# A change to a kernel

A Trainium2 kernel in raw Bass. Each change is traced through the code before it is run; then its result is given, and at the end why.

## The inputs

From the reference program:

~~~python
D_MODEL = 1024
BATCH = 1
SEQ = 256
DEPTH = 2
DEC_BATCH = 8
DEC_SEQ = 8
PAST_LEN = 2048
PAGE_SIZE = 128
N_META = 16
SSD_EXPAND = 2
D_INNER = SSD_EXPAND * D_MODEL
HEAD_DIM = 64
N_HEADS = D_INNER // HEAD_DIM
N_GROUPS = 4
D_STATE = 128
CONV_K = 4
CONV_DIM = D_INNER + 2 * N_GROUPS * D_STATE
CHUNK = 128
POOL_WINDOWS = (2, 4, 8, 16)
N_POOL_GROUPS = 4
POOL_DIM = D_MODEL
POOL_GROUP_DIM = POOL_DIM // N_POOL_GROUPS
MAX_WIN = 16
D_FF = ((8 * D_MODEL // 3 + 127) // 128) * 128
IN_COLS = D_INNER + CONV_DIM + N_HEADS + POOL_DIM + 2 * D_MODEL
EPS = 1e-6
kernel_name = 'hybrid_ssd_pool_macaron_decode_step'
~~~

The reference program's inputs, by name, type and shape:

~~~text
x_prompt: float32 [1, 256, 1024]
x_sample: float32 [8, 8, 1024]
state_ssm: float32 [2, 8, 32, 64, 128]
state_conv: float32 [2, 8, 3, 3072]
state_pool: float32 [2, 8, 15, 1024]
meta_tokens: float32 [16, 1024]
ln_ffn1_pre: float32 [2, 1024]
ln_ffn1_post: float32 [2, 1024]
ffn1_w_in: float32 [2, 1024, 5632]
ffn1_w_out: float32 [2, 2816, 1024]
ln_mix_pre: float32 [2, 1024]
ln_mix_post: float32 [2, 1024]
w_in: float32 [2, 1024, 8224]
conv_w: float32 [2, 4, 3072]
conv_b: float32 [2, 3072]
dt_bias: float32 [2, 32]
a_log: float32 [2, 32]
d_skip: float32 [2, 32]
ssd_norm: float32 [2, 2048]
w_ssd_branch: float32 [2, 2048, 1024]
pool_w: float32 [2, 4, 256, 256]
pool_scale: float32 [2, 1024]
w_pool_branch: float32 [2, 1024, 1024]
w_out: float32 [2, 1024, 1024]
ln_ffn2_pre: float32 [2, 1024]
ln_ffn2_post: float32 [2, 1024]
ffn2_w_in: float32 [2, 1024, 5632]
ffn2_w_out: float32 [2, 2816, 1024]
~~~

## The kernel

This version passes the check below. Parts that the changes do not touch are left out, as marked.

~~~python
from contextlib import ExitStack
import concourse.bass as bass
from concourse import mybir
from concourse.alu_op_type import AluOpType as ALU
ACT = mybir.ActivationFunctionType
F32 = mybir.dt.float32
F32R = mybir.dt.float32r
P = 128
D_MODEL, D_FF, D_INNER, DEPTH = 1024, 2816, 2048, 2
N_HEADS, HEAD_DIM, N_GROUPS, D_STATE = 32, 64, 4, 128
SEQS, STEPS, N_META, SEQ = 8, 8, 16, 256
CONV_K, MAX_WIN = 4, 16
EPS = 1e-6
KD, KF, KI = D_MODEL // P, D_FF // P, D_INNER // P
SAMPLE = SEQS * STEPS
T = SAMPLE + N_META + SEQ
# ... lines 17 to 19 left out
NXBC = KI + 2 * N_GROUPS
HIST = CONV_K - 1
CSTRIDE = STEPS + HIST
CW = SEQS * CSTRIDE + HIST + N_META + SEQ
CP = SEQS * CSTRIDE
PHIST = MAX_WIN - 1
PSTRIDE = STEPS + PHIST
PW = SEQS * PSTRIDE + PHIST + N_META + SEQ
PP = SEQS * PSTRIDE
CKEEP = HIST * (SEQS + 1)
PKEEP = PHIST * (SEQS + 1)
UT = 8
RING = 4
OUT_UNITS = 3
AHEAD = 2
# ... lines 35 to 48 left out
C_ONE = C_LAT0 + P
C_META = C_ONE + P
C_SEL = C_META + P
C_BLK = C_SEL + N_HEADS
# ... lines 53 to 59 stand in the diff
N_VAL = 2 * KF + KI + 5 * KD
N_GATE = 2 * KF + KI + 2 * KD
N_SQ = 3 * KD + 3 * KD + KI
N_SUM = 3 * (KD - 1)
N_XSUM = 3 * (KD - 2)
N_STAT = 7
N_PBT = 2
ST_F1A, ST_F1B, ST_MA, ST_Y, ST_MB, ST_F2A, ST_F2B = range(N_STAT)
# ... lines 68 to 79 left out
EAB0 = 512 - T
# ... lines 81 to 87 stand in the diff
UNITS = N_M = 0
for _name, (_u, _m) in PHASES.items():
    U0[_name], M0[_name] = UNITS, N_M
    UNITS, N_M = UNITS + _u, N_M + _m
assert N_M == N_G and UNITS % RING == 0 and SEQS == UT
def z_at(t, last):
# ... lines 94 to 99 stand in the diff
XS_BANK, Z_BANK = 1, 0
CB_BANK = [(g + 2) % N_GROUPS for g in range(N_GROUPS)]
U_BANK, GATE_BANK, SB_BANK = 1, 2, 3
SO = SEQS * P + P
DK = 3 * N_HEADS
# ... lines 105 to 108 left out
def rep(ap, n, at):
    v = ap.unsqueeze(at)
    shape = list(v.shape)
    shape[at] = n
    return v.broadcast_to(shape)
def seqs(ap, stride):
    return ap.rearrange("p (b s) -> p b s", s=stride)
def build(nc, x_in, wts, par_in, con_in, own_dram, cst_in, pst_in, ssm_in, y_out, ssm_out, conv_out, pool_out):
    with ExitStack() as ctx:
        def sb(name, shape, dt=F32):
            return ctx.enter_context(nc.sbuf_tensor(name, shape, dt))
        def sem(name):
            return ctx.enter_context(nc.semaphore(name))
        align = 32
        b_at = -(-nc.sbuf_base // align) * align
        bhi = sb("bhi", [P, KF, T], F32R)
        blo = sb("blo", [P, KF, T], F32R)
# ... lines 126 to 128 left out
        ahi = sb("ahi", [P, KD, T], F32R)
        alo = sb("alo", [P, KD, T], F32R)
        wraw = sb("wraw", [P, RING, UT * P])
        whi = sb("whi", [P, RING, UT * P], F32R)
        wlo = sb("wlo", [P, RING, UT * P], F32R)
        fo = sb("fo", [P, KD, T])
        bc = sb("bc", [P, 2 * N_GROUPS, T])
        par = sb("par", [P, DEPTH, NPAR])
        con = sb("con", [P, NCON])
# ... lines 138 to 146 left out
        rpre = sb("rpre", [P, T])
        rpost = sb("rpost", [P, T])
        ta_at = -(-nc.sbuf_base // align) * align
        t_a = sb("t_a", [P, RING, T])
# ... lines 151 to 155 left out
        ea = sb("ea", [P, N_HEADS])
        ss = sb("ss", [P, T], F32R)
        dec = sb("dec", [P, 2 * DK + SEQS * N_HEADS])
        ztile = sb("ztile", [P, P])
        cm = sb("cm", [P, SEQS // 2, 2, 2 * STEPS])
# ... lines 161 to 166 stand in the diff
            def take(self, *shape, rows=P):
                n = 1
                for d in shape:
                    n *= d
                v = self.ap[0:rows, self.at:self.at + n]
                self.at += n
                if len(shape) > 1:
                    names = "abc"[:len(shape)]
                    v = v.rearrange(f"p ({' '.join(names)}) -> p {' '.join(names)}", **dict(zip(names, shape)))
                return v
# ... lines 177 to 180 left out
        pst = c.take(2, P)
        bm = c.take(SEQS, P, rows=SAMPLE)
        c = Carve(flat(sq))
        sp = c.take(6, DK)
# ... lines 185 to 190 stand in the diff
                              for name, at in (("first_lo", ta_at), ("first_hi", tb_at)))
        c = Carve(tail[0][:, :])
        bt = c.take(N_GROUPS, 3, P)
        bcur = c.take(3, P)
# ... lines 195 to 207 left out
        gb = [ctx.enter_context(nc.psum_tensor(f"gb{i}", [P, 512], F32)) for i in range(RING)]
        kb = [ctx.enter_context(nc.psum_tensor(f"kb{i}", [P, 512], F32)) for i in range(4)]
# ... lines 210 to 215 left out
        w_landed = [sem(f"w_landed{i}") for i in range(RING)]
        w_rawfree = sem("w_raw_free")
        w_hi = sem("w_hi_ready")
        w_lo = sem("w_lo_ready")
        w_free = sem("w_free")
        g_full = sem("gemm_bank_full")
        g_out = sem("gemm_bank_evicted")
# ... lines 223 to 235 left out
        xbc_done = sem("xbc_tile_ready")
# ... lines 237 to 241 left out
        a4_done = sem("log_decays_ready")
        cum_full = sem("cumulated_ready")
# ... lines 244 to 277 left out
        cso_free = sem("conv_rows_stored")
# ... lines 279 to 284 stand in the diff
            return (fo, x) if without_meta(L, stat) else (x, fo)
        def tri(c):
            return (C_TRI0 if c == 0 else C_TRI1)
# ... lines 288 to 305 stand in the diff
        @block.gpsimd
        def _(pool):
            pool.sem_inc(w_rawfree, RING)
            def lo(u, s):
                pool.wait_ge(w_hi, u + 1)
                pool.tensor_tensor(wlo[:, s, :], wraw[:, s, :], whi[:, s, :].bitcast(F32), ALU.subtract).then_inc(w_lo, 1)
                pool.wait_ge(w_lo, u + 1)
                pool.sem_inc(w_rawfree, 1)
            def ahead(L, u):
                lo(L * UNITS + u + AHEAD, (u + AHEAD) % RING)
            def run(L, u0, u1):
                n = (u1 - u0) // RING
                with pool.Fori(0, n) as i:
                    for s in range(RING):
                        lo(L * UNITS + u0 + AHEAD + RING * i + s, (u0 + AHEAD + s) % RING)
                for u in range(u0 + n * RING, u1):
                    ahead(L, u)
            def causal(L, g):
# ... lines 324 to 327 left out
                pool.tensor_tensor(late, late, rep(cc(C_TRI1), 2, 1), ALU.mult).then_inc(cb_causal, 1)
            def sum_x(L, u, n, s0):
# ... lines 330 to 332 left out
                for k in range(1, KD - 1):
# ... lines 334 to 336 left out
                    else:
# ... lines 338 to 344 stand in the diff
                pool.wait_ge(st_landed, 16 * (L * KI + t) + 16)
                pool.wait_ge(so_free, 16 * (L * KI + t) + 16)
# ... lines 347 to 353 stand in the diff
                sum_x(L, 0, 0, 0)
                if L == 0:
                    pool.wait_ge(s_con, 16)
                    pool.tensor_copy(maskr[:, :], cc(C_TRI1, 2 * P))
# ... lines 358 to 364 stand in the diff
                    for j in range(TILES_PER_GROUP):
# ... lines 366 to 372 stand in the diff
        def _(act):
            act.sem_inc(xbc_done, 1)
# ... lines 375 to 379 left out
            def split(u, slot):
                act.wait_ge(w_free, u + 1)
                act.activation(whi[:, slot, :], wraw[:, slot, :], ACT.Copy).then_inc(w_hi, 1)
            def ahead(L, phase, n, step=0):
                slot = slot_of(phase, n + AHEAD)
                u = L * UNITS + step + (U0[phase] + n + AHEAD)
# ... lines 386 to 391 stand in the diff
                scale = (4.0 if e else 1.0) / (D_INNER if n == ST_Y else D_MODEL)
                act.activation(rtok[:, 0, :], kb[1][:, 0:3], ACT.Sqrt, bias=eps[:, e:e + 1], scale=scale).then_inc(sd_done, 1)
            def fourth_unit(L, phase, full):
                n = 1 + AHEAD
                u, slot = L * UNITS + U0[phase] + n, slot_of(phase, n)
                act.wait_ge(w_landed[slot], L * (UNITS // RING * 16) + (U0[phase] + n - slot) * (16 // RING) + 16)
                act.wait_ge(g_full, full)
                act.activation(whi[:, slot, :], wraw[:, slot, :], ACT.Copy).then_inc(w_hi, 1)
# ... lines 400 to 465 left out
            def head_weights(L, t):
                rows = slice(0, 2 * N_HEADS)
# ... lines 468 to 477 left out
            def group_c_apart(L, g):
                act.wait_ge(consts, 1)
                act.wait_ge(xbc_done, L * NXBC + N_GROUPS + g + 2)
# ... lines 481 to 484 left out
            def first_chunk_state(L, t):
                act.wait_ge(cs_full, L * KI + t + 1)
                act.activation(pst[:, 0, :], kb[3][:, 0:P], ACT.Copy).then_inc(c0_done, 1)
            def evict_ys(L, t):
                act.wait_ge(ys_full, L * KI + t + 1)
                act.activation(ysb[:, :], kb[2][:, 0:P], ACT.Copy).then_inc(ys_done, 1)
            def store_rows(L, c, n):
                act.wait_ge(cso_done, L * NXBC + c + n)
# ... lines 493 to 513 stand in the diff
                act.wait_ge(val_in, L * N_VAL + V_Y + t + 1)
                act.activation(bhi[:, t, :], zb, ACT.Copy, scale=par[:, L, bass.ds(G_SSD + t, 1)]).then_inc(hi_done, 1)
# ... lines 516 to 538 left out
            for L in range(DEPTH):
# ... lines 540 to 550 left out
                if L:
                    act.wait_ge(cso_free, L * STORES * 16)
# ... lines 553 to 559 stand in the diff
                        act.activation(sp[:, 2, :], sp[:, 1, :], ACT.Exp, scale=-1.0).then_inc(dt_b, 1)
                    if c == 2:
                        act.wait_ge(dt_a, L * 2 + 2)
                        act.activation(sp[:, 4, :], sp[:, 3, :], ACT.Ln).then_inc(dt_b, 1)
                    if c == 2 * N_GROUPS - 2:
                        act.wait_ge(cum_full, L + 1)
                        act.activation(dec[:, :], kb[3][:, 0:2 * DK + SEQS * N_HEADS], ACT.Exp).then_inc(dec_done, 1)
                        evict_bt(L, 2)
                        evict_bt(L, 3)
# ... lines 569 to 574 stand in the diff
                        evict_cb(L, 0)
                        evict_cb(L, 1)
                load_states(L, 0)
                evict_cb(L, 2)
# ... lines 579 to 584 stand in the diff
                with act.Fori(0, N_GROUPS - 1) as g:
# ... lines 586 to 588 left out
                for j in range(TILES_PER_GROUP):
# ... lines 590 to 607 stand in the diff
                        act.dma_start(pool_out[L, :, :, :], pso).then_inc(pso_free, 16)
                        act.wait_ge(g_full, L * N_G + M0["pw"])
                    act.wait_ge(val_in, L * N_VAL + V_U + k + 1)
                    act.activation(first_hi[:, k, :] if k < 2 else bhi[:, k, :], pooled[:, k, :], ACT.Copy).then_inc(hi_done, 1)
                g = 0
                for n, groups in enumerate(PW_UNITS):
                    ahead(L, "pw", n)
                    for m in range(2 * g, 2 * (g + groups)):
                        act.wait_ge(g_full, L * N_G + M0["pw"] + m + 1)
# ... lines 617 to 648 left out
        def _(dve):
# ... lines 650 to 685 left out
            def update_x(L, gain, stat, nxt=None, ahead=0):
                xb, ob = held(L, stat)
                w = width(L, stat)
                apart = stat == ST_MB and without_meta(L, ST_F2A)
# ... lines 690 to 736 left out
            def conv(L, c, m, bank):
                dve.wait_ge(g_full, L * N_G + m + 1)
                dve.wait_ge(cso_done, L * NXBC + c)
                h3 = seqs(xp[:, 0:CP], CSTRIDE)
# ... lines 741 to 823 left out
            for L in range(DEPTH):
# ... lines 825 to 840 left out
                out_tiles(L, "f1o", S_F1)
# ... lines 842 to 855 left out
                def dt_2():
                    dve.wait_ge(dt_b, L * N_PBT + 1)
                    dve.tensor_scalar(sp[:, 3, :], sp[:, 2, :], 1.0, None, ALU.add).then_inc(dt_a, 1)
                    dve.drain()
                    dve.tensor_scalar(sp[:, 5, :], sp[:, 3, :], -1.0, 1e-30, ALU.add, ALU.add)
                    dve.drain()
                    dve.reciprocal(sp[:, 1, :], sp[:, 5, :])
                    dve.drain()
                def dt_3():
                    dve.wait_ge(dt_b, L * N_PBT + 2)
                    dve.tensor_scalar(sp[:, 5, :], sp[:, 4, :], 1e-30, None, ALU.add)
                    dve.drain()
                    dve.tensor_tensor(sp[:, 1, :], sp[:, 1, :], sp[:, 5, :], ALU.mult)
                    dve.drain()
                    dve.tensor_tensor(sp[:, 1, :], sp[:, 1, :], sp[:, 2, :], ALU.mult)
                    dve.drain()
                    dtf = dt[:, :, :].rearrange("p c h -> p (c h)")
# ... lines 873 to 880 stand in the diff
                    dve.tensor_copy(ss[0:64, :], cum[0:64, 0:T])
                    dve.tensor_scalar(ncum[:, :], cum[:, T:T + DK], -1.0, None, ALU.mult)
                    dve.drain()
                    dve.tensor_tensor(ss[32:64, :], cum[32:64, 0:T], ss[32:64, :].bitcast(F32), ALU.subtract).then_inc(ss_done, 1)
                between = {0: dt_1, 1: dt_2, 2: dt_3, N_GROUPS + 1: rows}
                for c in range(2 * N_GROUPS):
# ... lines 887 to 889 left out
                    dve.drain()
# ... lines 891 to 910 left out
                dve.drain()
                dve.wait_ge(s_ph, 16 * (L + 1))
                dve.wait_ge(so_free, 16 * (L + 1) * KI + 16)
# ... lines 914 to 932 stand in the diff
                    for lvl in range(w + 1):
# ... lines 934 to 936 left out
                        dve.drain()
# ... lines 938 to 940 left out
                    dve.drain()
# ... lines 942 to 945 left out
                    dve.scalar_tensor_tensor(o[:, SAMPLE:T], src[:, p0:PW], inv, b[:, p0:PW], ALU.mult, ALU.subtract).then_inc(val_in, 1)
                    if k == 0:
                        inverse(L, ST_Y, rpost, False)
                    if k == KD - 1:
                        dve.wait_ge(cso_free, 16 * STORES * (L + 1))
# ... lines 951 to 957 stand in the diff
                    dve.tensor_tensor(fo[:, k, :], t_a[:, 1, :], t_b[:, 0, :], ALU.mult)
                    dve.drain()
                for k in range(2, KD):
                    dve.wait_ge(hi_done, L * N_HI + H_U + k + 1)
                    dve.tensor_tensor(blo[:, k, :], pooled[:, k, :], bhi[:, k, :].bitcast(F32), ALU.subtract).then_inc(b_done, 1)
                dve.sem_inc(s_hfree, 1)
                for m in range(KD):
                    dve.wait_ge(hi_done, L * N_HI + H_PW + m + 1)
                    dve.scalar_tensor_tensor(blo[:, KD + m, :], gb[m % RING][:, 0:T], par[:, L, G_PS + m:G_PS + m + 1],
                                             bhi[:, KD + m, :].bitcast(F32), ALU.mult, ALU.subtract).then_inc(b_done, 1)
                    dve.drain()
                    dve.sem_inc(g_out, 1)
# ... lines 970 to 992 left out
        def _(pe):
# ... lines 994 to 997 left out
            def unit(L, u, slot, bank, hi, lo, k0, first, last, tiles=UT, w0=0, fresh=True, behind=None, n=T):
                if fresh:
                    pe.wait_ge(w_lo, L * UNITS + u + 1)
                for j in range(tiles):
                    w = slice((w0 + j) * P, (w0 + j + 1) * P)
                    xh, xl = hi[:, k0 + j, 0:n], lo[:, k0 + j, 0:n]
                    ins = pe.matmul(gb[bank][:, 0:n], whi[:, slot, w], xh, start=first and j == 0, stop=False)
                    if fresh and j == 0:
                        ins.then_inc(w_free, 1)
                    pe.matmul(gb[bank][:, 0:n], whi[:, slot, w], xl, start=False, stop=False)
                    ins = pe.matmul(gb[bank][:, 0:n], wlo[:, slot, w], xh, start=False, stop=last and j == tiles - 1)
                    if last and j == tiles - 1:
                        ins.then_inc(g_full, 1)
                    if behind:
                        behind(j)
            def unit_high_first(L, u, slot, bank, m, n=T):
                room(L, m)
                pe.wait_ge(w_hi, L * UNITS + u + 1)
                for j in range(UT):
                    w = slice(j * P, (j + 1) * P)
                    ins = pe.matmul(gb[bank][:, 0:n], whi[:, slot, w], ahi[:, j, 0:n], start=j == 0, stop=False)
                    if j == 0:
                        ins.then_inc(w_free, 1)
                    pe.matmul(gb[bank][:, 0:n], whi[:, slot, w], alo[:, j, 0:n], start=False, stop=False)
                pe.wait_ge(w_lo, L * UNITS + u + 1)
                for j in range(UT):
                    w = slice(j * P, (j + 1) * P)
                    ins = pe.matmul(gb[bank][:, 0:n], wlo[:, slot, w], ahi[:, j, 0:n], start=False, stop=j == UT - 1)
# ... lines 1026 to 1031 stand in the diff
            def keep_busy(n, bank=0):
                for _ in range(n):
                    pe.matmul(gb[bank][:, 0:2 * P], identr[:, :], maskr[:, :], start=True, stop=True)
# ... lines 1035 to 1068 left out
            def first_units(L, phase, a0, h0, n, stat):
# ... lines 1070 to 1072 left out
                for k in range(KD + late):
                    todo = [(s, k - late if s == RING - 1 else k) for s in range(RING)]
                    todo = [(s, j) for s, j in todo if 0 <= j < KD]
                    apart = k < KD - 1
# ... lines 1077 to 1080 left out
                    for s, j in todo:
# ... lines 1082 to 1093 left out
                        if k == KD - 1 and s == 0:
# ... lines 1095 to 1098 left out
                            first = column_sums(L, stat, kb[1], acc, True, False, x_sum, L * N_XSUM + (n + 1) * (KD - 2))
# ... lines 1100 to 1110 left out
            def ffn(L, p, a0, h0, b0, n, n_in, n_out):
# ... lines 1112 to 1118 left out
                with pe.Fori(0, KD // RING) as i:
                    for j in range(RING):
                        room(L, M0[p + "o"] + RING * i + j)
                        for s in range(OUT_UNITS):
                            c = OUT_UNITS * j + s
                            pe.wait_ge(b_done, L * N_B + b0 + min(KF, UT * (s + 1)))
# ... lines 1125 to 1127 left out
            def log_l(L, t):
# ... lines 1129 to 1132 left out
                pe.matmul(gb[3][:, T:2 * T - EAB0], selw[:, P:P + EA], ss[:, EAB0:T], start=True, stop=True).then_inc(l_full, 1)
            def x_token_major(L, t, q):
                pe.wait_ge(xbc_done, L * NXBC + 2 * N_GROUPS + t + 2)
# ... lines 1136 to 1153 stand in the diff
                    pe.wait_ge(b_ready, L * N_GROUPS + g + 1)
# ... lines 1155 to 1163 left out
                if not last:
                    pe.wait_ge(e_exp, 2 * kt + 2)
                    log_l(L, t + 1)
# ... lines 1167 to 1173 stand in the diff
                for r in range(2):
                    for a in range(SEQS // 2):
                        b = 2 * a + r
# ... lines 1177 to 1182 stand in the diff
                    pe.matmul(kb[1][:, c0:c0 + n], pst[:, c - 1, :], bc[:, cg, c0:c0 + n], start=True, stop=True)
                pe.wait_ge(ys_done, kt + 1)
                of_token = cc(C_ID).rearrange("p (a r) -> p a r", a=SEQS // 2)[:, :, 0:2 * STEPS]
                pe.matmul(kb[1][:, 0:SAMPLE], ysb[:, :], of_token, start=True, stop=True).then_inc(y_full, 1)
# ... lines 1187 to 1189 left out
                for b in range(SEQS // 2):
                    for r in range(2):
                        rows = slice(r * half, (r + 1) * half)
# ... lines 1193 to 1197 left out
            for L in range(DEPTH):
                ffn(L, "f1", 0, 0, 0, 0, ST_F1A, ST_F1B)
# ... lines 1200 to 1210 stand in the diff
                        pe.wait_ge(bt_free, L * N_GROUPS + g - 1)
                    for c, (c0, n) in enumerate(CHUNKS):
                        ins = pe.transpose(kb[g % 2][:, c * P:(c + 1) * P], bc[:, g, c0:c0 + P], cc(C_ID))
                    ins.then_inc(bt_full, 1)
                for c in range(N_GROUPS - 1, N_GROUPS + 2):
                    from_bc(c)
                    if c == N_GROUPS - 1:
                        pe.wait_ge(dt_raw, L + 1)
# ... lines 1219 to 1236 stand in the diff
                b_token_major(3)
                def b_times_c(g):
                    pe.wait_ge(xbc_done, L * NXBC + N_GROUPS + g + 2)
                    for c, (c0, n) in enumerate(CHUNKS):
                        ins = pe.matmul(kb[CB_BANK[g]][:, c0:c0 + n], bc[:, g, c0:c0 + P], bc[:, N_GROUPS + g, c0:c0 + n], start=True, stop=True)
                    ins.then_inc(cb_full, 1)
                def fill(n):
# ... lines 1244 to 1250 stand in the diff
                b_times_c(1)
                pe.wait_ge(xbc_done, L * NXBC + 2 * N_GROUPS)
                log_l(L, 0)
                pe.wait_ge(bt_free, L * N_GROUPS + 3)
# ... lines 1255 to 1263 stand in the diff
                pe.matmul(kb[1][:, SAMPLE:CHUNKS[0][1]], ztile[:, :], bc[:, N_GROUPS, SAMPLE:CHUNKS[0][1]], start=True, stop=True)
                per = TILES_PER_GROUP
                with pe.Fori(0, N_GROUPS - 1) as g:
                    for j in range(per):
# ... lines 1268 to 1288 stand in the diff
                        pe.wait_ge(b_done, L * N_B + KF + KI + 2 * (g + 1))
                        for mm in range(2):
                            m = 2 * g + mm
                            room(L, M0["pw"] + m)
                            hi, lo = (bhi, blo) if g else (first_hi, first_lo)
                            unit(L, U0["pw"] + n, slot_of("pw", n), m % RING, hi, lo, 2 * g, True, True, 2, 4 * h + 2 * mm, h == mm == 0)
                        g += 1
                with pe.Fori(0, KD // 2) as i:
                    for j in range(2):
                        from_a(L, U0["pbr"] + RING * i + 2 * j, 2 * j, M0["pbr"] + RING * i + 2 * j, 2 * j)
                        room(L, M0["pbr"] + RING * i + 2 * j + 1)
                        pe.wait_ge(b_done, L * N_B + KF + KI + 2 * KD)
# ... lines 1301 to 1311 left out
def kernel(**inputs):
# ... lines 1313 to 1319 left out
    wts = np.zeros((DEPTH, UNITS, UT, P, P), np.float32)
# ... lines 1321 to 1337 left out
    at = D_INNER + NXBC * P
# ... lines 1339 to 1349 left out
    for n, groups in enumerate(PW_UNITS):
        for h in range(groups):
            pw = tiles(f["pool_w"][:, g])
# ... lines 1353 to 1355 left out
    wts = np.ascontiguousarray(wts.transpose(0, 1, 3, 2, 4)).reshape(DEPTH * UNITS, P, UT * P)
# ... lines 1357 to 1361 left out
    for at, n in ((G_F1A, "ln_ffn1_pre"), (G_F1B, "ln_ffn1_post"), (G_MA, "ln_mix_pre"), (G_MB, "ln_mix_post"),
                  (G_F2A, "ln_ffn2_pre"), (G_F2B, "ln_ffn2_post"), (G_PS, "pool_scale")):
# ... lines 1364 to 1371 left out
    con = np.zeros((P, NCON), np.float32)
# ... lines 1373 to 1375 left out
    before = ar[:, None] <= ar[None, :]
# ... lines 1377 to 1421 left out
~~~

## The check

Each version is built for the chip and then run in the instruction-level simulator with its race detector on. The run must end, and the outputs must be finite and agree with the reference within bounds. A version can fail by a data race, a semaphore race, a deadlock, NaN or inf, wrong values, a read of memory that it has not written, or a refusal by the build. The simulator fills memory that was never written with NaN and refuses most reads of bytes that still belong to an earlier tile.

## Change 1, to the kernel above

~~~diff
--- before.py
+++ after.py
@@ -53,7 +53,9 @@
 C_CNT = C_BLK + SEQS
 NCON = C_CNT + 4 * PHIST
 STORES = KI // 4 + 1
-N_G = 2 * (2 * KF + KD) + 1 + 2 * N_GROUPS + 2 * KI + 3 * KD + KD + 2 * KD + KD
+EARLY = (2, 5)
+N_EARLY = 2 * len(EARLY)
+N_G = 2 * (2 * KF + KD) + 1 + 2 * N_GROUPS + 2 * KI + 3 * KD - N_EARLY + KD + 2 * KD + KD
 N_A = 3 * KD
 N_B = 2 * KF + KI + 3 * KD
 N_HI = N_A + N_B
@@ -81,7 +83,7 @@
 PW_UNITS = (2, 1, 1)
 PHASES = {
     "f1i": (2 * KF, 2 * KF), "f1o": (OUT_UNITS * KD, KD), "dt": (1, 1), "bc": (2 * N_GROUPS, 2 * N_GROUPS),
-    "ssd": (2 * KI, 2 * KI), "mix": (4 * KD, 3 * KD), "pw": (len(PW_UNITS), KD),
+    "ssd": (2 * KI, 2 * KI), "mix": (4 * KD, 3 * KD - N_EARLY), "pw": (len(PW_UNITS), KD),
     "pbr": (2 * KD, 2 * KD), "wo": (KD, KD), "f2i": (2 * KF, 2 * KF), "f2o": (OUT_UNITS * KD, KD),
 }
 U0, M0 = {}, {}
@@ -94,6 +96,29 @@
     return 2 * t + (1 if last else 2)
 def slot_of(phase, n):
     return (U0[phase] + n) % RING
+def early_at(i):
+    return U0["bc"] + (4, 6, 8, 12)[i]
+def bc_at(c):
+    return U0["bc"] + c + min(max(c - N_GROUPS + 1, 0), N_EARLY - 1)
+def mix_at(k):
+    return U0["mix"] + N_EARLY + 4 * k - 2 * sum(e < k for e in EARLY)
+def mix_bank_at(k):
+    return M0["mix"] + 3 * k - 2 * sum(e < k for e in EARLY)
+def stored_at(u):
+    for i in range(N_EARLY):
+        if u == early_at(i):
+            return U0["mix"] + 4 * EARLY[i // 2] + i % 2
+    for c in range(2 * N_GROUPS):
+        if u == bc_at(c):
+            return U0["bc"] + c
+    if u == U0["ssd"] + N_EARLY - 1:
+        return U0["ssd"]
+    if U0["ssd"] + N_EARLY < u < U0["mix"] + N_EARLY:
+        return u - N_EARLY
+    for k in range(KD):
+        if mix_at(k) <= u < mix_at(k + 1):
+            return U0["mix"] + 4 * k + u - mix_at(k) + (2 if k in EARLY else 0)
+    return u
 def z_bank(last):
     return SB_BANK if last else Z_BANK
 TILES_PER_GROUP = KI // N_GROUPS
@@ -161,6 +186,7 @@
         ysb = sb("ysb", [P, P])
         st = sb("st", [P, SEQS * P])
         eab = sb("eab", [P, 2, T])
+        early = sb("early", [P, N_EARLY, T])
         class Carve:
             def __init__(self, ap):
                 self.ap, self.at = ap, 0
@@ -185,6 +211,7 @@
         a4 = c.take(3, 2, N_HEADS)
         c = Carve(flat(sq)[:, T:])
         lx = c.take(2, T)
+        own_a = c.take(SEQS, N_HEADS, rows=SAMPLE)
         xs = t_b[:, 2:4, :]
         cso = Carve(flat(t_a)[:, 2 * T:]).take(NXBC, CKEEP)
         first_lo, first_hi = (nc.alloc_sbuf_tensor_at(name, [P, 2, T], F32R, offset=at + 2 * T * 4)
@@ -279,6 +306,9 @@
         pso_done = sem("pool_rows_staged")
         pso_free = sem("pool_rows_stored")
         s_out = sem("y_stored")
+        e_full = sem("early_unit_full")
+        e_done = sem("early_unit_evicted")
+        e_gate = sem("early_gate_scaled")
         def cc(c, n=P, rows=P):
             return con[0:rows, c:c + n]
         def held(L, stat):
@@ -288,18 +318,28 @@
         block = ctx.enter_context(nc.Block())
         @block.sync
         def _(sp_):
-            def unit(u, slot):
+            def unit(u, slot, back=0):
                 sp_.wait_ge(w_rawfree, u + 1)
-                sp_.dma_start(wraw[:, slot, :], wts[u, :, :]).then_inc(w_landed[slot], 16)
-            def units(L, u0, u1):
+                sp_.dma_start(wraw[:, slot, :], wts[u - back, :, :]).then_inc(w_landed[slot], 16)
+            def units(L, u0, u1, back=0):
                 with sp_.Fori(u0 // RING, u1 // RING) as i:
                     for s in range(RING):
-                        unit(L * UNITS + RING * i + s, s)
+                        unit(L * UNITS + RING * i + s, s, back)
+            def apart(L, u0, u1):
+                for u in range(u0, u1):
+                    unit(L * UNITS + u, u % RING, u - stored_at(u))
             for L in range(DEPTH):
                 units(L, 0, U0["f1o"])
                 sp_.wait_ge(s_hfree, L + 1)
                 sp_.dma_start(cst[:, :, :], cst_in[L, :, :, :]).then_inc(s_hist, 16)
-                units(L, U0["f1o"], UNITS)
+                scan = -(-(U0["ssd"] + N_EARLY) // RING) * RING
+                mixed = mix_at(1) // RING * RING
+                past = -(-mix_at(KD) // RING) * RING
+                units(L, U0["f1o"], U0["dt"])
+                apart(L, U0["dt"], scan)
+                units(L, scan, mixed, N_EARLY)
+                apart(L, mixed, past)
+                units(L, past, UNITS)
             for s in range(AHEAD):
                 sp_.wait_ge(w_rawfree, DEPTH * UNITS + s + 1)
                 sp_.dma_start(wraw[:, s, :], wts[s, :, :]).then_inc(w_landed[s], 16)
@@ -338,7 +378,7 @@
                         pool.wait_ge(x_sum, L * N_XSUM + n * (KD - 2) + k - 1)
                         pool.tensor_tensor(acc[:, 0:w], acc[:, 0:w], sq[:, k % RING, 0:w], ALU.add).then_inc(x_sum, 1)
             def ssd_step(L, t, q, last):
-                u = U0["ssd"] + 2 * t
+                u = U0["ssd"] + N_EARLY + 2 * t
                 if not last:
                     lo(L * UNITS + u + 1 + AHEAD, slot_of("ssd", 2 * q + 1 + AHEAD))
                 pool.wait_ge(dec_done, L + 1)
@@ -347,7 +387,7 @@
                 ds_ = dec[:, 2 * DK:].rearrange("p (b h) -> p b h", b=SEQS)[:, :, bass.ds(2 * t, 2)]
                 pool.tensor_tensor(so[:, 0:SEQS * P].rearrange("p (b h d) -> p b h d", b=SEQS, h=2),
                                    st[:, :].rearrange("p (b h d) -> p b h d", b=SEQS, h=2), rep(ds_, HEAD_DIM, 3), ALU.mult).then_inc(st_dec, 1)
-                lo(L * UNITS + U0["ssd"] + z_at(t, last) + AHEAD, slot_of("ssd", z_at(q + 2, last) + AHEAD))
+                lo(L * UNITS + U0["ssd"] + N_EARLY + z_at(t, last) + AHEAD, slot_of("ssd", z_at(q + 2, last) + AHEAD))
             for s in range(AHEAD):
                 lo(s, s)
             for L in range(DEPTH):
@@ -358,7 +398,7 @@
                     pool.tensor_copy(identr[:, :], cc(C_ID)).then_inc(consts, 1)
                 run(L, 2, U0["dt"])
                 sum_x(L, U0["dt"], 1, S_X1)
-                run(L, U0["dt"] + 2, U0["ssd"] + 1)
+                run(L, U0["dt"] + 2, U0["ssd"] + N_EARLY + 1)
                 for g in range(N_GROUPS):
                     causal(L, g)
                 with pool.Fori(0, N_GROUPS - 1) as g:
@@ -366,7 +406,7 @@
                         ssd_step(L, TILES_PER_GROUP * g + j, j % 2, False)
                 for j in range(TILES_PER_GROUP):
                     ssd_step(L, KI - TILES_PER_GROUP + j, j % 2, j == TILES_PER_GROUP - 1)
-                run(L, U0["mix"], U0["f2i"])
+                run(L, U0["mix"] + N_EARLY, U0["f2i"])
                 sum_x(L, U0["f2i"], 2, S_X2)
                 run(L, U0["f2i"] + 2, UNITS)
         @block.scalar
@@ -386,6 +426,12 @@
                 at = L * (UNITS // RING * 16) + step * (16 // RING) + (U0[phase] + n + AHEAD - slot) * (16 // RING) + 16
                 act.wait_ge(w_landed[slot], at)
                 split(u, slot)
+            def split_at(L, u):
+                act.wait_ge(w_landed[u % RING], L * (UNITS // RING * 16) + u // RING * 16 + 16)
+                split(L * UNITS + u, u % RING)
+            def evict_early(L, i, bank):
+                act.wait_ge(e_full, L * N_EARLY + i + 1)
+                act.activation(early[:, i, :], bank[:, 0:T], ACT.Copy).then_inc(e_done, 1)
             def root(L, n):
                 act.wait_ge(stat_full, L * N_STAT + n + 1)
                 e = 1 if n in (ST_F1B, ST_F2B) else 0
@@ -493,21 +539,21 @@
                 act.dma_start(conv_out[bass.ds(L * NXBC + c, n), :, :].rearrange("c p k -> p c k"), cso[:, bass.ds(c, n), :]).then_inc(cso_free, 16)
             def ssd_step(L, t, q, rows, last, g_next=None, store=False):
                 if not last:
-                    ahead(L, "ssd", 1 + 2 * q, 2 * t - 2 * q)
+                    ahead(L, "ssd", N_EARLY + 1 + 2 * q, 2 * t - 2 * q)
                     first_chunk_state(L, t)
                     exp_l(L, t + 1, 1 - q)
                     silu_xbc(L, 2 * N_GROUPS + t + 1, xs[:, 1 - q, :], XS_BANK, rows)
                 z = z_at(t, last)
                 if last:
                     first_chunk_state(L, t)
-                else:
-                    evict_ys(L, t)
-                ahead(L, "ssd", z_at(q, last), 2 * t - 2 * q)
+                evict_ys(L, t)
+                ahead(L, "ssd", N_EARLY + z_at(q, last), 2 * t - 2 * q)
                 act.wait_ge(g_out, L * N_G + M0["ssd"] + z + 1 + RING)
                 zb = gb[z_bank(last)][:, 0:T]
                 act.activation(zb, zb, ACT.Silu).then_inc(gate_done, 1)
                 if last:
-                    evict_ys(L, t)
+                    split_at(L, mix_at(0) + 2)
+                    split_at(L, mix_at(0) + 3)
                 else:
                     act.wait_ge(st_dec, L * KI + t + 1)
                     load_states(L, t + 1)
@@ -553,7 +599,7 @@
                 history(L, 0)
                 for c in range(2 * N_GROUPS):
                     if c < 2 * N_GROUPS - 1:
-                        ahead(L, "dt", c + 3)
+                        split_at(L, U0["dt"] + 5 + c)
                     if c == 1:
                         act.activation(ea[:, :], par[:, L, G_AL:G_AL + N_HEADS], ACT.Exp)
                         act.wait_ge(dt_a, L * 2 + 1)
@@ -569,6 +615,10 @@
                         act.wait_ge(ss_done, L + 1)
                         head_weights(L, 0)
                     silu_xbc(L, c, bc[:, c, :], (1 + c) % RING)
+                    if c in (2, 3, 5):
+                        i = (2, 3, 5).index(c)
+                        evict_early(L, i, kb[(2, 3, 1)[i]])
+                        split_at(L, U0["dt"] + 12 + i)
                     if c in (N_GROUPS, N_GROUPS + 1):
                         evict_bt(L, c - N_GROUPS)
                     if c == 2 * N_GROUPS - 2:
@@ -579,6 +629,8 @@
                 evict_cb(L, 3)
                 silu_xbc(L, 2 * N_GROUPS, xs[:, 0, :], XS_BANK)
                 exp_l(L, 0, 0)
+                evict_early(L, 3, gb[Z_BANK])
+                split_at(L, U0["dt"] + 15)
                 store_rows(L, 0, 2 * N_GROUPS)
                 head_weights(L, 1)
                 group_c_apart(L, 0)
@@ -590,18 +642,21 @@
                     ssd_step(L, KI - TILES_PER_GROUP + j, j % 2,
                              j < TILES_PER_GROUP - 2, j == TILES_PER_GROUP - 1, store=j == TILES_PER_GROUP - 1)
                 act.dma_start(ph, pst_in[L, :, :, :]).then_inc(s_ph, 16)
-                def gate(m, first):
-                    ahead(L, "mix", 0, 4 * m)
-                    ahead(L, "mix", 1, 4 * m)
-                    if first:
-                        root(L, ST_Y)
-                    ahead(L, "mix", 2, 4 * m)
-                    act.wait_ge(g_out, L * N_G + M0["mix"] + 3 * m + 2 + RING)
+                for m in range(KD):
+                    at = mix_at(m) + AHEAD
+                    if m in EARLY:
+                        split_at(L, at)
+                        act.wait_ge(e_gate, L * len(EARLY) + EARLY.index(m) + 1)
+                    else:
+                        if m:
+                            split_at(L, at)
+                            split_at(L, at + 1)
+                        else:
+                            root(L, ST_Y)
+                        split_at(L, at + 2)
+                        act.wait_ge(g_out, L * N_G + mix_bank_at(m) + 2 + RING)
                     act.activation(t_b[:, 0, :], t_a[:, 0, :], ACT.Sigmoid).then_inc(gate_done, 1)
-                    ahead(L, "mix", 3, 4 * m)
-                gate(0, True)
-                with act.Fori(1, KD) as m:
-                    gate(m, False)
+                    split_at(L, mix_at(m + 1) + AHEAD - 1)
                 for k in range(KD):
                     if k == 2:
                         act.wait_ge(pso_done, L + 1)
@@ -873,8 +928,10 @@
                     dve.scalar_tensor_tensor(dtf, sp[:, 0, :], 0.0, sp[:, 1, :], ALU.max, ALU.add)
                     dve.drain()
                     for c in range(3):
-                        ins = dve.scalar_tensor_tensor(a4[:, c, :, :], rep(dt[:, c, :], 2, 1), -1.0, rep(ea[:, :], 2, 1), ALU.mult, ALU.mult)
-                    ins.then_inc(a4_done, 1)
+                        dve.scalar_tensor_tensor(a4[:, c, :, :], rep(dt[:, c, :], 2, 1), -1.0, rep(ea[:, :], 2, 1), ALU.mult, ALU.mult)
+                    dve.drain()
+                    dve.tensor_tensor(own_a[:, :, :], rep(a4[0:SAMPLE, 0, 0, :], SEQS, 1), rep(con[0:SAMPLE, C_BLK:C_BLK + SEQS], N_HEADS, 2),
+                                      ALU.mult).then_inc(a4_done, 1)
                 def rows():
                     dve.wait_ge(cum_full, L + 1)
                     cum = kb[2]
@@ -914,19 +971,30 @@
                 for k in range(KD):
                     w = k // 2
                     b = up[k % 2]
-                    m = M0["mix"] + 3 * k
-                    dve.wait_ge(g_full, L * N_G + m + 1)
+                    m = mix_bank_at(k)
+                    if k in EARLY:
+                        i = EARLY.index(k)
+                        dve.wait_ge(e_done, L * N_EARLY + 2 * i + 2)
+                        u_in, gate_in, s_full = early[:, 2 * i, :], early[:, 2 * i + 1, :], m + 1
+                    else:
+                        dve.wait_ge(g_full, L * N_G + m + 1)
+                        u_in, gate_in, s_full = gb[U_BANK][:, 0:T], gb[GATE_BANK][:, 0:T], m + 3
                     h3 = seqs(b[:, 0:PP], PSTRIDE)
                     dve.tensor_copy(h3[:, :, 0:PHIST], seqs(ph[:, k, :], PHIST))
-                    dve.tensor_tensor(h3[:, :, PHIST:PSTRIDE], seqs(gb[U_BANK][:, 0:SAMPLE], STEPS), seqs(rpre[:, 0:SAMPLE], STEPS), ALU.mult)
-                    dve.tensor_tensor(b[:, PP + PHIST:PW], gb[U_BANK][:, SAMPLE:T], rpre[:, SAMPLE:T], ALU.mult).then_inc(g_out, 1)
+                    dve.tensor_tensor(h3[:, :, PHIST:PSTRIDE], seqs(u_in[:, 0:SAMPLE], STEPS), seqs(rpre[:, 0:SAMPLE], STEPS), ALU.mult)
+                    ins = dve.tensor_tensor(b[:, PP + PHIST:PW], u_in[:, SAMPLE:T], rpre[:, SAMPLE:T], ALU.mult)
+                    if k not in EARLY:
+                        ins.then_inc(g_out, 1)
                     dve.drain()
                     dve.tensor_copy(seqs(pso[:, k, 0:SEQS * PHIST], PHIST), h3[:, :, STEPS:PSTRIDE])
                     ins = dve.tensor_copy(pso[:, k, SEQS * PHIST:PKEEP], b[:, PW - PHIST:PW])
                     if k == KD - 1:
                         ins.then_inc(pso_done, 1)
-                    dve.wait_ge(g_full, L * N_G + m + 2)
-                    dve.tensor_tensor(t_a[:, 0, :], gb[GATE_BANK][:, 0:T], rpre[:, :], ALU.mult).then_inc(g_out, 1)
+                    if k in EARLY:
+                        dve.tensor_tensor(t_a[:, 0, :], gate_in, rpre[:, :], ALU.mult).then_inc(e_gate, 1)
+                    else:
+                        dve.wait_ge(g_full, L * N_G + m + 2)
+                        dve.tensor_tensor(t_a[:, 0, :], gate_in, rpre[:, :], ALU.mult).then_inc(g_out, 1)
                     if k == 0:
                         inverse_root(L, ST_Y)
                     src, done = b, 0
@@ -951,7 +1019,7 @@
                         for i in range(2):
                             dve.wait_ge(hi_done, L * N_HI + H_U + i + 1)
                             dve.tensor_tensor(first_lo[:, i, :], pooled[:, i, :], first_hi[:, i, :].bitcast(F32), ALU.subtract).then_inc(b_done, 1)
-                    dve.wait_ge(g_full, L * N_G + m + 3)
+                    dve.wait_ge(g_full, L * N_G + s_full)
                     dve.tensor_tensor(t_a[:, 1, :], gb[SB_BANK][:, 0:T], rpost[:, :], ALU.mult).then_inc(g_out, 1)
                     dve.drain()
                     dve.wait_ge(gate_done, L * N_GATE + KF + KI + k + 1)
@@ -1026,6 +1094,8 @@
                 ins.then_inc(g_full, 1)
             def room(L, m, back=RING):
                 pe.wait_ge(g_out, L * N_G + m + 1 + RING - back)
+            def evicted(L, m):
+                pe.wait_ge(g_out, L * N_G + m + 1 + RING)
             def from_a(L, u, slot, m, bank, n=T):
                 room(L, m)
                 unit(L, u, slot, bank, ahi, alo, 0, True, True, n=n)
@@ -1136,18 +1206,32 @@
                 for c, (c0, n) in enumerate(CHUNKS):
                     ins = pe.transpose(kb[0][:, c * P:(c + 1) * P], xs[:, q, c0:c0 + P], cc(C_ID))
                 ins.then_inc(xt_full, 1)
+            def mix_unit(L, k, n):
+                evicted(L, M0["mix"] + n - 3 if k == 0 else mix_bank_at(max(e for e in range(k) if e not in EARLY)) + n)
+                unit(L, mix_at(k) + n, (mix_at(k) + n) % RING, (U_BANK, GATE_BANK)[n], ahi, alo, 0, True, True)
+            def early_unit(L, i, bank):
+                u = early_at(i)
+                pe.wait_ge(w_lo, L * UNITS + u + 1)
+                for j in range(UT):
+                    w = slice(j * P, (j + 1) * P)
+                    ins = pe.matmul(bank[:, 0:T], whi[:, u % RING, w], ahi[:, j, :], start=j == 0, stop=False)
+                    if j == 0:
+                        ins.then_inc(w_free, 1)
+                    pe.matmul(bank[:, 0:T], whi[:, u % RING, w], alo[:, j, :], start=False, stop=False)
+                    ins = pe.matmul(bank[:, 0:T], wlo[:, u % RING, w], ahi[:, j, :], start=False, stop=j == UT - 1)
+                ins.then_inc(e_full, 1)
             def ssd_step(L, t, q, g, first, last):
                 kt = L * KI + t
                 n0 = CHUNKS[0][1]
                 if not last:
                     pe.wait_ge(g_out, L * N_G + M0["ssd"] + 2 * t + 1 + RING)
                     pe.wait_ge(xbc_done, L * NXBC + 2 * N_GROUPS + t + 2)
-                    unit(L, U0["ssd"] + 2 * t + 1, slot_of("ssd", 2 * q + 1), XS_BANK, ahi, alo, 0, True, True)
+                    unit(L, U0["ssd"] + N_EARLY + 2 * t + 1, slot_of("ssd", 2 * q + 1), XS_BANK, ahi, alo, 0, True, True)
                 else:
                     pe.wait_ge(g_out, L * N_G + M0["ssd"] + 2 * t + 1 + RING)
                     pe.wait_ge(m_done, kt + 1)
                     pe.wait_ge(e_exp, 2 * kt + 2)
-                    unit(L, U0["ssd"] + z_at(t, last), slot_of("ssd", z_at(q + 2, last)), z_bank(last), ahi, alo, 0, True, True)
+                    unit(L, U0["ssd"] + N_EARLY + z_at(t, last), slot_of("ssd", z_at(q + 2, last)), z_bank(last), ahi, alo, 0, True, True)
                 pe.wait_ge(xd_done, kt + 1)
                 pe.wait_ge(so_done, kt + 1)
                 if first:
@@ -1167,7 +1251,8 @@
                 pe.wait_ge(b_done, L * N_B + KF + t)
                 cg = N_GROUPS + g
                 if not last:
-                    unit(L, U0["ssd"] + z_at(t, last), slot_of("ssd", z_at(q + 2, last)), Z_BANK, ahi, alo, 0, True, True)
+                    pe.wait_ge(e_done, N_EARLY * (L + 1))
+                    unit(L, U0["ssd"] + N_EARLY + z_at(t, last), slot_of("ssd", z_at(q + 2, last)), Z_BANK, ahi, alo, 0, True, True)
                 pe.wait_ge(st_landed, 16 * (L * KI + t) + 16)
                 if first:
                     pe.wait_ge(cm_ready, L * N_GROUPS + g + 1)
@@ -1177,6 +1262,8 @@
                         ins = pe.matmul(kb[2][32 * a:32 * a + 2 * STEPS, 0:P], cm[:, a, r, :], st[:, b * P:(b + 1) * P],
                                         start=r == 0, stop=r == 1)
                 ins.then_inc(ys_full, 1)
+                if last:
+                    mix_unit(L, 0, 0)
                 pe.wait_ge(p_done, kt + 1)
                 for c in (1, 2):
                     c0, n = CHUNKS[c]
@@ -1200,11 +1287,11 @@
                 first_units(L, "dt", KD, H_X1, 1, ST_MA)
                 def from_bc(c):
                     if c == RING - 1:
-                        unit_high_first(L, U0["bc"] + c, slot_of("bc", c), (1 + c) % RING, M0["bc"] + c)
+                        unit_high_first(L, bc_at(c), bc_at(c) % RING, (1 + c) % RING, M0["bc"] + c)
                         return
                     if c >= RING:
                         pe.wait_ge(xbc_done, L * NXBC + c - RING + 2)
-                    from_a(L, U0["bc"] + c, slot_of("bc", c), M0["bc"] + c, (1 + c) % RING)
+                    from_a(L, bc_at(c), bc_at(c) % RING, M0["bc"] + c, (1 + c) % RING)
                 def b_token_major(g):
                     pe.wait_ge(xbc_done, L * NXBC + g + 2)
                     if g >= 2:
@@ -1219,18 +1306,23 @@
                         for k, (c0, n) in enumerate(CHUNKS):
                             ins = pe.transpose(kb[1][:, k * P:(k + 1) * P], t_a[:, 0, c0:c0 + P], cc(C_ID))
                         ins.then_inc(dt_full, 1)
+                        early_unit(L, 0, kb[2])
+                    elif c == N_GROUPS:
+                        early_unit(L, 1, kb[3])
                 b_token_major(0)
+                pe.wait_ge(e_done, L * N_EARLY + 1)
+                early_unit(L, 2, kb[1])
                 from_bc(N_GROUPS + 2)
+                pe.wait_ge(e_done, L * N_EARLY + 2)
                 pe.wait_ge(a4_done, L + 1)
                 for c, (c0, n) in enumerate(CHUNKS):
                     pe.matmul(kb[2][0:64, c0:c0 + n], a4[0:n, c, :, :].rearrange("p r h -> p (r h)"), cc(tri(c), n, n), start=True, stop=True)
                     pe.matmul(kb[2][:, T + c * N_HEADS:T + (c + 1) * N_HEADS], cc(tri(c), P, n), a4[0:n, c, 0, :], start=True, stop=True)
                     pe.matmul(kb[3][:, c * N_HEADS:(c + 1) * N_HEADS], cc(C_LAT0 if c == 0 else C_LAT1, P, n), a4[0:n, c, 0, :], start=True, stop=True)
                     pe.matmul(kb[3][:, DK + c * N_HEADS:DK + (c + 1) * N_HEADS], cc(C_META if c == 0 else C_ONE, P, n), a4[0:n, c, 0, :], start=True, stop=True)
-                for b in range(SEQS):
-                    ins = pe.matmul(kb[3][:, 2 * DK + b * N_HEADS:2 * DK + (b + 1) * N_HEADS], con[0:SAMPLE, C_BLK + b:C_BLK + b + 1].broadcast_to([SAMPLE, P]),
-                                    a4[0:SAMPLE, 0, 0, :], start=True, stop=True)
-                ins.then_inc(cum_full, 1)
+                pe.matmul(kb[3][:, 2 * DK:2 * DK + SEQS * N_HEADS], cc(C_ONE, P, SAMPLE), own_a[:, :, :].rearrange("p b h -> p (b h)"),
+                          start=True, stop=True).then_inc(cum_full, 1)
+                pe.wait_ge(e_done, L * N_EARLY + 3)
                 b_token_major(1)
                 from_bc(N_GROUPS + 3)
                 b_token_major(2)
@@ -1244,7 +1336,8 @@
                     for _ in range(n):
                         pe.matmul(kb[2][:, 0:2 * P], identr[:, :], maskr[:, :], start=True, stop=True)
                 pe.wait_ge(xbc_done, L * NXBC + 2 * N_GROUPS - RING + 2)
-                from_a(L, U0["ssd"], slot_of("ssd", 0), M0["ssd"], XS_BANK)
+                x0 = U0["ssd"] + N_EARLY - 1
+                from_a(L, x0, x0 % RING, M0["ssd"], XS_BANK)
                 pe.wait_ge(ss_done, L + 1)
                 b_times_c(0)
                 pe.wait_ge(dec_done, L + 1)
@@ -1255,9 +1348,9 @@
                 b_times_c(2)
                 pe.wait_ge(bt_free, L * N_GROUPS + 4)
                 pe.wait_ge(cb_free, L * N_GROUPS + 1)
-                fill(10)
+                early_unit(L, 3, gb[Z_BANK])
                 b_times_c(3)
-                fill(16)
+                fill(4)
                 pe.wait_ge(cb_free, L * N_GROUPS + 3)
                 x_token_major(L, 0, 0)
                 pe.wait_ge(cb_free, (L + 1) * N_GROUPS)
@@ -1268,21 +1361,21 @@
                         ssd_step(L, per * g + j, j % 2, g, j == 0, False)
                 for j in range(per):
                     ssd_step(L, KI - per + j, j % 2, N_GROUPS - 1, j == 0, j == per - 1)
-                def mix(k, first):
-                    for n, bank in ((0, U_BANK), (1, GATE_BANK)):
-                        room(L, M0["mix"] + 3 * k + n, 3)
-                        unit(L, U0["mix"] + 4 * k + n, slot_of("mix", n), bank, ahi, alo, 0, True, True)
-                    if first:
+                for k in range(KD):
+                    at, m = mix_at(k), mix_bank_at(k)
+                    if k not in EARLY:
+                        for n in range(2):
+                            if k + n:
+                                mix_unit(L, k, n)
+                        at, m = at + 2, m + 2
+                    if k == 0:
                         pe.wait_ge(b_done, L * N_B + KF + KI)
                         mean(L, ST_Y)
-                    room(L, M0["mix"] + 3 * k + 2, 3)
+                    evicted(L, M0["mix"] - 1 if k == 0 else mix_bank_at(k) - 1)
                     for n in range(2):
-                        unit(L, U0["mix"] + 4 * k + 2 + n, slot_of("mix", 2 + n), SB_BANK, bhi, blo, UT * n, n == 0, n == 1)
-                        if first and n == 0:
+                        unit(L, at + n, (at + n) % RING, SB_BANK, bhi, blo, UT * n, n == 0, n == 1)
+                        if k == n == 0:
                             spread(L, ST_Y)
-                mix(0, True)
-                with pe.Fori(1, KD) as k:
-                    mix(k, False)
                 g = 0
                 for n, groups in enumerate(PW_UNITS):
                     for h in range(groups):
~~~

### Trace

1. Hunks, in order.
- Constants: `EARLY`, `N_EARLY`=4; `N_G` and the mix bank count fall by 4.
- Maps `early_at`, `bc_at`, `mix_at`, `mix_bank_at`, `stored_at`.
- Memory: new SBUF `early` [128,4,336]; `own_a` carved from `sq`.
- Semaphores `e_full`, `e_done`, `e_gate`.
- Sync queue: unit loads go through `stored_at` or `back`.
- Pool: `lo` indices and `run` bounds shift by 4.
- Act: `split_at`, `evict_early`; ssd, bc and mix splits reordered; `evict_ys` order for the last tile.
- DVE: `own_a` product before `a4_done`; mix reads `early` for k=2 and 5.
- PE: `early_unit` into kb[2], kb[3], kb[1], gb[0]; the per-sequence matmuls become one; `mix_unit`; shifted units.

2. Unit numbers. KF=22, KD=8, KI=16 give U0: f1i 0, f1o 44, dt 68, bc 69, ssd 77, mix 109, pw 141, pbr 144, and UNITS=236. `early_at` gives 73, 75, 77, 81. `bc_at` gives 69, 70, 71, 72, 74, 76, 78, 79. The first ssd unit is 77+3=80 and the next is 77+4+1=82. PE use is therefore 69 to 82 with no gap: 72, 73e, 74, 75e, 76, 77e, 78, 79, 80, 81e. PE program order agrees: `from_bc(3)`, early 0, `from_bc(4)`, early 1, `from_bc(5)`, `b_token_major(0)`, early 2, `from_bc(6)`, `from_bc(7)`, x0, early 3.

3. `mix_at` gives 113, 117, 121, 123, 127, 131, 133, 137, and 141 for k=8, which meets pw. k=2 and k=5 take two units each. `mix_bank_at` removes two banks after each of these, in agreement with `N_G`. This closes.

4. Does the sync queue load the right rows? scan=84, mixed=116, past=144. `apart` covers 68..83: 73→117, 75→118, 77→129, 81→130, 80→77, 82→78. `units(84,116,back=4)` maps 113→109, correct for mix 0. `apart` 116..143: 121→109+8+0+2=119, the first remaining unit of k=2; 141 maps to itself. Loads are strictly in unit order, each behind `sp_.wait_ge(w_rawfree, u + 1)`. This closes.

5. Does Pool keep unit order? `run(L, U0["dt"] + 2, U0["ssd"] + N_EARLY + 1)` runs `lo` over units 72 to 83, in order. `ssd_step` at t=0 then does 77+4+1+2=84. Each `lo(u)` waits `w_hi >= u+1` and then gives one `w_rawfree`. Pool is ordered, so `w_hi >= u+1` must mean that u+1 splits have been made.

6. Does Act split in unit order? Before the change, `ahead(L, "dt", c + 3)` made 68+c+3+2=73+c, for c=0..6: 73 to 79, and the first ssd step made 77+1+2=80. So units up to 72 are split ahead of the loop, and the count of `w_hi` equals the next unit. In the new loop `split_at(L, U0["dt"] + 5 + c)` again makes 73+c. But the added lines after `silu_xbc` are `if c in (2, 3, 5):` with `split_at(L, U0["dt"] + 12 + i)`, giving 80 at c=2, 81 at c=3 and 82 at c=5. By hand:
- c=0: 73. c=1: 74.
- c=2: 75, then 80.
- c=3: 76, then 81.
- c=4: 77.
- c=5: 78, then 82.
- c=6: 79; later 83.
Every unit appears once, but 80 comes before 76. Does anything make that harmless?

7. Follow L=0, c=2. Split 75 is made, so `w_hi`=76. `silu_xbc` for c=2 and `evict_early(L, 0, kb[2])` follow; the latter needs early unit 73, whose high and low parts exist by then. Act next runs `split_at(L, 80)`: slot 80%4=0, and the wait is `w_landed[0] >= 80//4*16+16 = 336`. Slot 0 receives units 0, 4, ..., 76: twenty loads, at most 320. Only the load of unit 80 reaches 336.

8. Who lets that load go? Sync waits `w_rawfree >= 81`. Pool gives 4 at the start and one per `lo`, so 77 calls are needed, that is units 0 to 76. `lo(76)` waits `w_hi >= 77`. `w_hi` stands at 76, and the only incrementer is Act's split activation. Act is at the wait for 336. The cycle is Act (`w_landed[0]`) → sync (`w_rawfree`) → Pool (`w_hi`) → Act. The engines have their own streams and meet only through semaphores, as the Trainium skill's architecture page states, so nothing else lets Act pass its own wait. Other incrementers of `w_rawfree` or `w_hi` in printed lines: `fourth_unit` also splits, for unit 71, already counted among those up to 72. The omitted lines are unchanged, and with one extra split there the passing version would already have been off by one at unit 80. The cycle holds on every schedule.

9. Could the split of 80 also fail otherwise? Its second wait, `w_free >= 81`, needs later PE units, beyond those whose low parts Pool can have made, so it would be stuck there too. PE meanwhile finishes 74 and 75 and stops at unit 76, whose `w_lo` never comes.

10. Might an earlier fault be met before this? `early_unit(0)` writes kb[2] after `dt_full`, in the gap before the `cum` matmuls; those wait `e_done >= L*4+2`, which covers the evictions of kb[2] and kb[3]. The dt transposes go to kb[1], not kb[2]. The earlier users of kb[2] and kb[3] stand in omitted lines; no clash is visible. `early[:, 0, :]` is written by Act from PSUM into its own fresh tile, a legal engine and memory.

11. `own_a`: the `c` region of `sq` from T holds `lx` (672 words) and `own_a` (256), ending at 336+928=1264, within 4*336=1344 if `sq` has RING rows, as its index `k % RING` suggests. DVE drains after `a4` before reading it. In the product, element (b,h) is a4 times the block mask, and a ones matmul sums over 64 rows: the same value as the replaced loop. Output 256 columns from 192 is 448, within one bank of 512.

12. Later places. `evict_early(3)` reads gb[0] after PE's stop; `ssd_step` waits `e_done >= 4*(L+1)` before gb[0] is rewritten. In the mix loop Act splits for m=0 only at+2 and then `mix_at(1)+1`; units 115 and 116 come from the last `ssd_step` (`mix_at(0)+2`, +3), then 117 and 118. At m=2: 123 and then 124; in order. Space: `early` adds 5,376 bytes per partition; the total cannot be formed from the printed lines.

13. Weighing. The address maps, the Pool order and the mix order hold. The one fault found is Act's split order at c=2, where unit 80 is demanded while unit 76, which shares ring slot 0, has not been split. It is certain in the first layer and precedes every output. The forecast is a hang: Act, the sync queue and Pool wait on each other for ever.

Verdict before the run: it deadlocks (chance of passing: 4 in 100).

### Result

The version deadlocked.

~~~text
DeadlockException: Deadlock detected!
simulate(): machine quiescent with 43 timeline(s) still parked — deadlock:
  core 0 I-165: parked on SemWait { wait: SyncWait { sync_type: semaphore, id: 111, ant_name: Some("w_raw_free"), wait_mode: sem_ge_imm, wait_value: Some(81), wait_reg: None }, receive_overhead_ns: 0 }
  core 0 I-1770: parked on SemWait { wait: SyncWait { sync_type: semaphore, id: 107, ant_name: Some("w_landed0"), wait_mode: sem_ge_imm, wait_value: Some(336), wait_reg: None }, receive_overhead_ns: 4 }
  core 0 I-5054: parked on SemWait { wait: SyncWait { sync_type: semaphore, id: 171, ant_name: Some("conv_rows_staged"), wait_mode: sem_ge_imm, wait_value: Some(4), wait_reg: None }, receive_overhead_ns: 7 }
  core 0 I-705: parked on SemWait { wait: SyncWait { sync_type: semaphore, id: 112, ant_name: Some("w_hi_ready"), wait_mode: sem_ge_reg, wait_value: None, wait_reg: Some("Pool_tmp_702") }, receive_overhead_ns: 35 }
  core 0 I-9164: parked on SemWait { wait: SyncWait { sync_type: semaphore, id: 113, ant_name: Some("w_lo_ready"), wait_mode: sem_ge_imm, wait_value: Some(77), wait_reg: None }, receive_overhead_ns: 29 }
[cut]
~~~

## Trying a fix

Steps 6 to 8: I-1770's `w_landed0` >= 336 is the split of 80, I-165's 81 its load, I-9164's 77 unit 76. Both `split_at` lines must count in demand order. Separately, `early_unit(L, 3, gb[Z_BANK])` rewrites bc 7's bank before any printed `xbc_done` wait covers it.

~~~diff
--- before.py
+++ after.py
@@ -600,5 +600,5 @@
                 for c in range(2 * N_GROUPS):
                     if c < 2 * N_GROUPS - 1:
-                        split_at(L, U0["dt"] + 5 + c)
+                        split_at(L, U0["dt"] + 5 + c + sum(e < c for e in (2, 3, 5)))
                     if c == 1:
                         act.activation(ea[:, :], par[:, L, G_AL:G_AL + N_HEADS], ACT.Exp)
@@ -619,5 +619,5 @@
                         i = (2, 3, 5).index(c)
                         evict_early(L, i, kb[(2, 3, 1)[i]])
-                        split_at(L, U0["dt"] + 12 + i)
+                        split_at(L, U0["dt"] + 6 + c + i)
                     if c in (N_GROUPS, N_GROUPS + 1):
                         evict_bt(L, c - N_GROUPS)
@@ -1349,4 +1349,5 @@
                 pe.wait_ge(bt_free, L * N_GROUPS + 4)
                 pe.wait_ge(cb_free, L * N_GROUPS + 1)
+                pe.wait_ge(xbc_done, L * NXBC + 2 * N_GROUPS + 1)
                 early_unit(L, 3, gb[Z_BANK])
                 b_times_c(3)
~~~

Act now splits 73, 74, 75, 76, 77, 78, 79, 80, 81, 82, then 83: each once and in ring order. Each needs the PE unit three earlier to have started, which likely holds at every c. The wait for 9 on `xbc_done` is the one `b_times_c(3)` makes next; it adds no cycle, since Act needs nothing of `early_unit(3)` before `silu_xbc` of c=7, and it orders that `silu_xbc` before `gb[0]` is rewritten. A hidden clash in left-out carve or bank lines remains the main risk. Chance of passing: 80 in 100.

The patched version passed the check.

The run confirms that the patched version ends with right values and no reported race; it was not run on a chip. The two `split_at` lines cure the hang and keep all four early units. No run tested the added `xbc_done` wait alone, so its need is not proven; it rests partly on left-out lines.

## Why change 1 failed

The rule is the code's own: sync loads in unit order, and Pool's `lo` and Act's splits must follow that one order. Before the change, each pass of the c loop but the last made a single split, and the last made none, so the order held by itself.

A chip would hang too, since these are ordinary semaphore waits that no engine could satisfy.

A bank may be rewritten only after its last reader. `fill(10)` stood where `early_unit(L, 3, gb[Z_BANK])` now stands, and it did not write that bank.

The trace in hindsight. The forecast was right. Steps 6 to 8 decided it and hold, and the message bears out their 336 and 81, while the value of its `w_hi_ready` wait is held in a register and not shown; its `w_lo_ready` wait fits step 9.

Step 6's units up to 72 split before the loop, step 9's `w_free` count and step 11's "if `sq` has RING rows" rest on left-out lines. The first result supports the first of these; it settles neither of the others. The patched version's pass reports no clash in the carve.

Step 12 looked only at what follows `evict_early(3)` on gb[0], not at the earlier reader of that bank. So it missed the likely overlap with the c=7 read, which no run tested alone.

To carry over. When units are inserted into a ring whose loads are issued strictly in order, list the unit numbers in the program order of every engine that handles them, and check that each list follows the order of the loads wherever the semaphores only count units. Check also who last read each bank an inserted unit writes.
